# SSD decode-state update: feature-major x·dt, PE transposes of broadcast columns, and B applied as a per-partition scalar on VectorE

A Trainium2 kernel in raw Bass, reviewed for correctness before it was run.

## The reference

~~~python
import math
import jax, jax.numpy as jnp
from jax import lax
import numpy as np
D_MODEL = 1024
BATCH = 1
SEQ = 256
DEPTH = 2
DEC_BATCH = 8
DEC_SEQ = 1
PAST_LEN = 2048
PAGE_SIZE = 128
N_AB_LAYERS = (DEPTH + 1) // 2
N_C_LAYERS = DEPTH // 2
CHUNK = 64
GLA_HEADS = 4
GLA_DK = D_MODEL // 2 // GLA_HEADS
GLA_DV = D_MODEL // GLA_HEADS
GLA_KEY = GLA_HEADS * GLA_DK
GLA_VAL = GLA_HEADS * GLA_DV
GLA_RANK = 16
GLA_NORMALIZER = 16.0
SSD_INNER = D_MODEL
SSD_HEADDIM = 64
SSD_HEADS = SSD_INNER // SSD_HEADDIM
SSD_STATE = 128
SSD_GROUPS = 2
SSD_CONV = 4
SSD_CONV_DIM = SSD_INNER + 2 * SSD_GROUPS * SSD_STATE
HG_EXPAND = 128
HG_HEADS = D_MODEL // HG_EXPAND
HG_F = HG_HEADS * HG_EXPAND
HG_I = D_MODEL
HG_DI = HG_I // HG_HEADS
N_EXPERTS = 16
N_GROUPS = 4
EXPERTS_PER_GROUP = N_EXPERTS // N_GROUPS
TOP_K = 2
D_FF_EXPERT = 512
ALPHA = (2 * DEPTH) ** 0.25
BETA = (8 * DEPTH) ** -0.25
EPS = 1e-5
AB_SPLITS = (GLA_KEY, GLA_KEY, GLA_VAL, GLA_VAL, GLA_RANK, SSD_INNER, SSD_CONV_DIM, SSD_HEADS)
AB_IN = sum(AB_SPLITS)
C_SPLITS = (HG_F, HG_F, HG_I, HG_I)
C_IN = sum(C_SPLITS)
kernel_name = 'hybrid_gla_ssd_hgrn2_moe_step'
F32 = jnp.float32
def split_cols(a, sizes):
    offs = np.cumsum(sizes)[:-1].tolist()
    return jnp.split(a, offs, axis=-1)
def heads(a, h):
    return a.reshape(a.shape[:-1] + (h, -1))
def layer_norm(x, w, b):
    xf = x.astype(F32)
    mu = xf.mean(-1, keepdims=True)
    var = jnp.square(xf - mu).mean(-1, keepdims=True)
    return ((xf - mu) * lax.rsqrt(var + EPS) * w + b).astype(x.dtype)
def rms_norm(x, w):
    xf = x.astype(F32)
    return (xf * lax.rsqrt(jnp.mean(xf * xf, -1, keepdims=True) + EPS) * w).astype(x.dtype)
def chunked_gated_linear(q, k, v, g, s0, scalar_decay, out_dtype):
    bsz, L = q.shape[0], q.shape[1]
    C = min(CHUNK, L)
    n = -(-L // C)
    pad = n * C - L
    def prep(a):
        a = jnp.pad(a.astype(F32), [(0, 0), (0, pad)] + [(0, 0)] * (a.ndim - 2))
        a = a.reshape((bsz, n, C) + a.shape[2:])
        return jnp.moveaxis(a, 1, 0)
    qc, kc, vc, gc = prep(q), prep(k), prep(v), prep(g)
    causal = jnp.tril(jnp.ones((C, C), bool))
    def step(S, inp):
        qb, kb, vb, gb = inp
        G = jnp.cumsum(gb, axis=1)
        G_last = G[:, -1]
        if scalar_decay:
            diff = G[:, :, None, :] - G[:, None, :, :]
            decay = jnp.exp(jnp.where(causal[None, :, :, None], diff, -jnp.inf))
            scores = jnp.einsum('bthk,bshk->btsh', qb, kb) * decay
            q_dec = qb * jnp.exp(G)[..., None]
            k_dec = kb * jnp.exp(G_last[:, None] - G)[..., None]
            s_dec = jnp.exp(G_last)[..., None, None]
        else:
            diff = G[:, :, None] - G[:, None, :]
            decay = jnp.exp(jnp.where(causal[None, :, :, None, None], diff, -jnp.inf))
            scores = jnp.einsum('bthk,bshk,btshk->btsh', qb, kb, decay)
            q_dec = qb * jnp.exp(G)
            k_dec = kb * jnp.exp(G_last[:, None] - G)
            s_dec = jnp.exp(G_last)[..., None]
        o = jnp.einsum('btsh,bshv->bthv', scores, vb) + jnp.einsum('bthk,bhkv->bthv', q_dec, S)
        S = S * s_dec + jnp.einsum('bshk,bshv->bhkv', k_dec, vb)
        return S, o
    S, o = lax.scan(step, s0.astype(F32), (qc, kc, vc, gc))
    o = jnp.moveaxis(o, 0, 1).reshape((bsz, n * C) + o.shape[3:])[:, :L]
    return o.astype(out_dtype), S.astype(s0.dtype)
def causal_conv(xbc, buf, w, b):
    L = xbc.shape[1]
    xp = jnp.concatenate([buf.astype(xbc.dtype), xbc], axis=1)
    out = b
    for j in range(SSD_CONV):
        out = out + xp[:, j:j + L] * w[j]
    return jax.nn.silu(out), xp[:, L:]
def ab_mixer(x, s_gla, s_ssd, s_conv, w_in, w_gk2, b_gk2, gla_norm_w, conv_w, conv_b,
             dt_bias, a_log, d_skip, ssd_norm_w, w_out):
    bsz, L, _ = x.shape
    q, k, v, g_out, lr, z, xbc, dt = split_cols(x @ w_in, AB_SPLITS)
    gk = jax.nn.log_sigmoid((lr @ w_gk2 + b_gk2).astype(F32)) / GLA_NORMALIZER
    o_gla, s_gla = chunked_gated_linear(heads(q, GLA_HEADS) * GLA_DK ** -0.5, heads(k, GLA_HEADS),
                                        heads(v, GLA_HEADS), heads(gk, GLA_HEADS), s_gla, False, x.dtype)
    o_gla = (rms_norm(o_gla, gla_norm_w) * jax.nn.silu(heads(g_out, GLA_HEADS))).reshape(bsz, L, GLA_VAL)
    xbc, s_conv = causal_conv(xbc, s_conv, conv_w, conv_b)
    xs, Bm, Cm = split_cols(xbc, (SSD_INNER, SSD_GROUPS * SSD_STATE, SSD_GROUPS * SSD_STATE))
    xs = heads(xs, SSD_HEADS)
    rep = SSD_HEADS // SSD_GROUPS
    Bm = jnp.repeat(heads(Bm, SSD_GROUPS), rep, axis=2)
    Cm = jnp.repeat(heads(Cm, SSD_GROUPS), rep, axis=2)
    dt = jax.nn.softplus(dt.astype(F32) + dt_bias.astype(F32))
    A = -jnp.exp(a_log.astype(F32))
    y, s_ssd = chunked_gated_linear(Cm, Bm * dt[..., None], xs, dt * A, s_ssd, True, x.dtype)
    y = y + d_skip[:, None].astype(y.dtype) * xs
    yz = y.reshape(bsz, L, SSD_INNER) * jax.nn.silu(z)
    yz = rms_norm(heads(yz, SSD_GROUPS), ssd_norm_w.reshape(SSD_GROUPS, -1)).reshape(bsz, L, SSD_INNER)
    out = jnp.concatenate([o_gla, yz], axis=-1) @ w_out
    return out, s_gla, s_ssd, s_conv
def hgrn_mixer(x, s_hg, w_in, lb, norm_w, w_out):
    bsz, L, _ = x.shape
    q, f, i, g = split_cols(x @ w_in, C_SPLITS)
    q = jax.nn.silu(q)
    lb = lb.astype(F32)
    forget = lb + (1.0 - lb) * jax.nn.sigmoid(f.astype(F32))
    o, s_hg = chunked_gated_linear(heads(q, HG_HEADS), heads(1.0 - forget, HG_HEADS), heads(i, HG_HEADS),
                                   heads(jnp.log(forget), HG_HEADS), s_hg, False, x.dtype)
    o = (rms_norm(o, norm_w) * jax.nn.silu(heads(g, HG_HEADS))).reshape(bsz, L, HG_I)
    return o @ w_out, s_hg
def moe(h, router_w, router_bias, w_gate, w_up, w_down):
    bsz, L, D = h.shape
    t = h.reshape(-1, D)
    scores = jax.nn.sigmoid((t @ router_w).astype(F32))
    sel = scores + router_bias.astype(F32)
    grp = lax.top_k(sel.reshape(-1, N_GROUPS, EXPERTS_PER_GROUP), TOP_K)[0].sum(-1)
    best = jnp.argmax(grp, axis=-1)
    in_group = (jnp.arange(N_EXPERTS) // EXPERTS_PER_GROUP)[None, :] == best[:, None]
    _, idx = lax.top_k(jnp.where(in_group, sel, -jnp.inf), TOP_K)
    w = jnp.take_along_axis(scores, idx, axis=-1)
    w = w / w.sum(-1, keepdims=True)
    gates = (jax.nn.one_hot(idx, N_EXPERTS, dtype=F32) * w[..., None]).sum(1)
    y = jnp.zeros(t.shape, F32)
    for e in range(N_EXPERTS):
        he = jax.nn.silu(t @ w_gate[e]) * (t @ w_up[e])
        y = y + gates[:, e:e + 1] * (he @ w_down[e])
    return y.astype(h.dtype).reshape(bsz, L, D)
def trunk(x, st_gla, st_ssd, st_conv, st_hg, p, lbs):
    new_gla, new_ssd, new_conv, new_hg = [], [], [], []
    for layer in range(DEPTH):
        j = layer // 2
        if layer % 2 == 0:
            mix, sg, ss, sc = ab_mixer(x, st_gla[j], st_ssd[j], st_conv[j], p['w_in_ab'][j], p['w_gk2'][j],
                                       p['b_gk2'][j], p['gla_norm_w'][j], p['conv_w'][j], p['conv_b'][j],
                                       p['dt_bias'][j], p['a_log'][j], p['d_skip'][j], p['ssd_norm_w'][j],
                                       p['w_out_ab'][j])
            new_gla.append(sg)
            new_ssd.append(ss)
            new_conv.append(sc)
        else:
            mix, sh = hgrn_mixer(x, st_hg[j], p['w_in_c'][j], lbs[layer], p['hg_norm_w'][j], p['w_out_c'][j])
            new_hg.append(sh)
        x = layer_norm(ALPHA * x + mix, p['ln1_w'][layer], p['ln1_b'][layer])
        ff = moe(x, p['router_w'], p['router_bias'], p['w_gate'][layer], p['w_up'][layer], p['w_down'][layer])
        x = layer_norm(ALPHA * x + ff, p['ln2_w'][layer], p['ln2_b'][layer])
    return x, jnp.stack(new_gla), jnp.stack(new_ssd), jnp.stack(new_conv), jnp.stack(new_hg)
def setup_inputs(seed: int = 0) -> dict:
    key = jax.random.key(seed)
    ks = iter(jax.random.split(key, 40))
    def nrm(shape, scale):
        return jax.random.normal(next(ks), shape, F32) * scale
    ab_off = np.cumsum((0,) + AB_SPLITS)
    ab_scale = np.ones(AB_IN, np.float32)
    ab_scale[ab_off[2]:ab_off[3]] = BETA
    ab_scale[ab_off[6]:ab_off[6] + SSD_INNER] = BETA
    c_off = np.cumsum((0,) + C_SPLITS)
    c_scale = np.ones(C_IN, np.float32)
    c_scale[c_off[2]:c_off[3]] = BETA
    dt0 = jnp.exp(jax.random.uniform(next(ks), (N_AB_LAYERS, SSD_HEADS), F32, math.log(1e-3), math.log(1e-1)))
    dt_bias = dt0 + jnp.log(-jnp.expm1(-dt0))
    a_log = jnp.log(jax.random.uniform(next(ks), (N_AB_LAYERS, SSD_HEADS), F32, 1.0, 16.0))
    return {
        'x_prompt': nrm((BATCH, SEQ, D_MODEL), 1.0),
        'x_sample': nrm((DEC_BATCH, DEC_SEQ, D_MODEL), 1.0),
        'state_gla': nrm((N_AB_LAYERS, DEC_BATCH, GLA_HEADS, GLA_DK, GLA_DV), 1.0),
        'state_ssd': nrm((N_AB_LAYERS, DEC_BATCH, SSD_HEADS, SSD_STATE, SSD_HEADDIM), 0.5),
        'state_conv': nrm((N_AB_LAYERS, DEC_BATCH, SSD_CONV - 1, SSD_CONV_DIM), 1.0),
        'state_hgrn': nrm((N_C_LAYERS, DEC_BATCH, HG_HEADS, HG_EXPAND, HG_DI), 1.0),
        'w_in_ab': nrm((N_AB_LAYERS, D_MODEL, AB_IN), D_MODEL ** -0.5) * jnp.asarray(ab_scale),
        'w_gk2': nrm((N_AB_LAYERS, GLA_RANK, GLA_KEY), GLA_RANK ** -0.5),
        'b_gk2': nrm((N_AB_LAYERS, GLA_KEY), 0.1),
        'gla_norm_w': 1.0 + nrm((N_AB_LAYERS, GLA_DV), 0.02),
        'conv_w': nrm((N_AB_LAYERS, SSD_CONV, SSD_CONV_DIM), SSD_CONV ** -0.5),
        'conv_b': nrm((N_AB_LAYERS, SSD_CONV_DIM), 0.02),
        'dt_bias': dt_bias,
        'a_log': a_log,
        'd_skip': 1.0 + nrm((N_AB_LAYERS, SSD_HEADS), 0.02),
        'ssd_norm_w': 1.0 + nrm((N_AB_LAYERS, SSD_INNER), 0.02),
        'w_out_ab': nrm((N_AB_LAYERS, GLA_VAL + SSD_INNER, D_MODEL), (GLA_VAL + SSD_INNER) ** -0.5 * BETA),
        'w_in_c': nrm((N_C_LAYERS, D_MODEL, C_IN), D_MODEL ** -0.5) * jnp.asarray(c_scale),
        'lower_bounds': nrm((DEPTH, HG_F), 0.1),
        'hg_norm_w': 1.0 + nrm((N_C_LAYERS, HG_DI), 0.02),
        'w_out_c': nrm((N_C_LAYERS, HG_I, D_MODEL), HG_I ** -0.5 * BETA),
        'router_w': nrm((D_MODEL, N_EXPERTS), D_MODEL ** -0.5),
        'router_bias': nrm((N_EXPERTS,), 0.01),
        'w_gate': nrm((DEPTH, N_EXPERTS, D_MODEL, D_FF_EXPERT), D_MODEL ** -0.5),
        'w_up': nrm((DEPTH, N_EXPERTS, D_MODEL, D_FF_EXPERT), D_MODEL ** -0.5),
        'w_down': nrm((DEPTH, N_EXPERTS, D_FF_EXPERT, D_MODEL), D_FF_EXPERT ** -0.5 * BETA),
        'ln1_w': 1.0 + nrm((DEPTH, D_MODEL), 0.02),
        'ln1_b': nrm((DEPTH, D_MODEL), 0.02),
        'ln2_w': 1.0 + nrm((DEPTH, D_MODEL), 0.02),
        'ln2_b': nrm((DEPTH, D_MODEL), 0.02),
    }
def reference(x_prompt, x_sample, state_gla, state_ssd, state_conv, state_hgrn,
              w_in_ab, w_gk2, b_gk2, gla_norm_w, conv_w, conv_b, dt_bias, a_log, d_skip, ssd_norm_w, w_out_ab,
              w_in_c, lower_bounds, hg_norm_w, w_out_c,
              router_w, router_bias, w_gate, w_up, w_down,
              ln1_w, ln1_b, ln2_w, ln2_b):
    p = dict(w_in_ab=w_in_ab, w_gk2=w_gk2, b_gk2=b_gk2, gla_norm_w=gla_norm_w, conv_w=conv_w, conv_b=conv_b,
             dt_bias=dt_bias, a_log=a_log, d_skip=d_skip, ssd_norm_w=ssd_norm_w, w_out_ab=w_out_ab,
             w_in_c=w_in_c, hg_norm_w=hg_norm_w, w_out_c=w_out_c, router_w=router_w, router_bias=router_bias,
             w_gate=w_gate, w_up=w_up, w_down=w_down, ln1_w=ln1_w, ln1_b=ln1_b, ln2_w=ln2_w, ln2_b=ln2_b)
    lbs = jax.nn.softmax(lower_bounds.astype(F32), axis=0)
    lbs = jnp.cumsum(lbs, axis=0) - lbs[0]
    bp = x_prompt.shape[0]
    def zeros_like_state(s):
        return jnp.zeros((s.shape[0], bp) + s.shape[2:], x_prompt.dtype)
    y_prompt, gla_p, ssd_p, conv_p, hg_p = trunk(x_prompt, zeros_like_state(state_gla), zeros_like_state(state_ssd),
                                                 zeros_like_state(state_conv), zeros_like_state(state_hgrn), p, lbs)
    y_sample, gla_s, ssd_s, conv_s, hg_s = trunk(x_sample, state_gla, state_ssd, state_conv, state_hgrn, p, lbs)
    return (y_prompt, y_sample, gla_p, ssd_p, conv_p, hg_p, gla_s, ssd_s, conv_s, hg_s)
_drawn_inputs = setup_inputs
def setup_inputs(seed=0):
    import zlib
    import numpy as np
    out = dict(_drawn_inputs(seed))
    spreads = {}
    factors = {'gla_norm_w': 3.294, 'ssd_norm_w': 3.456, 'hg_norm_w': 3.36}
    for name, (base, spread) in spreads.items():
        noise = np.random.default_rng([zlib.crc32(name.encode()), seed]).standard_normal(out[name].shape)
        drawn = base * np.exp(spread * noise) if base else spread * noise
        out[name] = __import__('jax').numpy.asarray(drawn.astype(out[name].dtype))
    for name, factor in factors.items():
        out[name] = (out[name] * factor).astype(out[name].dtype)
    return out
~~~

## The kernel before

This version passed the check below.

Parts that the change does not touch are left out, as marked.

~~~python
import itertools
from contextlib import ExitStack
import concourse.bass as bass
from concourse import mybir
F32 = mybir.dt.float32
ALU = mybir.AluOpType
ACT = mybir.ActivationFunctionType
AX = mybir.AxisListType.X
P = 128
D = 1024
DC = D // P
NP = 256
NB = 8
T = NP + NB
DEPTH = 2
ALPHA = (2 * DEPTH) ** 0.25
EPS = 1e-5
C = 64
NC = NP // C
CS = 128
NCS = NP // CS
E_N, E_G, E_K, FF = 16, 4, 2, 512
SLOTS = 6
SLOT_W = 4096
HEAD_SCALE = 128 ** -0.5
SSD_HEADS = 16
CAP = 64
PCAP = CAP - NB
PLIM = PCAP
DR = 64
NORM_GLA, NORM_SSD, NORM_HG = 256, 512, 128
BIG = 1.0e30
V_BGK, V_GLAN, V_SSDN, V_LN1W, V_LN1B, V_LN2W, V_LN2B, V_HGN, V_LB = 0, 4, 6, 14, 30, 46, 62, 78, 79
V_N = 95
FORGET0, VAL0, OGATE0 = 8, 16, 24
C_AHEAD = [FORGET0 + h for h in range(8)] + [0, VAL0, 1, VAL0 + 1]
C_LATER = [c for h in (0, 2, 4) for c in (h + 2, VAL0 + h + 2, OGATE0 + h // 2, h + 3, VAL0 + h + 3)]
C_ORDER = C_AHEAD + C_LATER + [OGATE0 + h for h in range(3, 8)]
C_FEED = (2, 2, 1, 2, 2, 1, 2, 2, 0, 2, 2, 2)
C_POINTS = [12] + [(DC * 12 + sum(C_FEED) * h + at) // DC
                   for h in range(8) for at in (sum(C_FEED[:4]), sum(C_FEED[:7]), sum(C_FEED))]
ROUTER_W = 32
VEC_N = V_N + DC * ROUTER_W + E_N + 8
Q0, K0, VV0, G0, Z0, XS0, B0, C0 = 0, 4, 8, 16, 24, 32, 40, 42
AB_CHUNKS = 44
AB_ORDER = [Q0, K0, VV0, VV0 + 1, Q0 + 1, K0 + 1, VV0 + 2, VV0 + 3,
# ... lines 47 to 52 left out
AB_AHEAD, AB_GLA, AB_SSD = 6, 8, 32
HEAD_FEED = (4, 4, 4, 5, 4, 4, 4, 4, 4, 4, 4, 3)
HEAD_POINTS = (sum(HEAD_FEED[:4]), sum(HEAD_FEED[:7]), sum(HEAD_FEED))
AB_POINTS = [AB_GLA] + [(DC * AB_GLA + HEAD_POINTS[2] * h + at) // DC for h in range(4) for at in HEAD_POINTS]
GLA_FILLS = [AB_ORDER[AB_POINTS[k]:AB_POINTS[k + 1]] for k in range(12)]
CONV = [c for fills in GLA_FILLS for c in fills if c >= XS0]
CONV_AT = {(1, "first"): [0], (1, "scores"): [1], (1, "late"): [2], (2, "first"): [3], (2, "scores"): [4], (2, "late"): [5],
           (2, "end"): [6], (3, "first"): [7], (3, "scores"): [8], (3, "late"): [9]}
TANH_AT = {(1, 1): [0], (1, 2): [1, 2], (2, 1): [3], (2, 2): [4, 5], (3, 0): [6], (3, 1): [7], (3, 2): [8, 9]}
SILU_AT = {(2, "first"): [0, 1], (2, "scores"): [2], (2, "end"): [3], (3, "first"): [4, 5], (3, "late"): [6, 7]}
GATED = [c for c in AB_ORDER if G0 <= c < XS0]
# ... lines 64 to 67 left out
def trunk_program(nc, ins, outs):
# ... lines 69 to 71 left out
    with ExitStack() as ctx:
        def sb(name, shape, dt=F32):
            return ctx.enter_context(nc.sbuf_tensor(name, shape, dt))
        sems = {}
        def sem(name):
            if name not in sems:
                sems[name] = ctx.enter_context(nc.semaphore(name))
            return sems[name]
        bank = [ctx.enter_context(nc.psum_tensor(f"bank{i}", [P, 512], F32)) for i in range(8)]
        ring = sb("ring", [P, SLOTS, SLOT_W])
        xT = sb("xT", [P, DC, T])
        A = sb("A", [P, AB_CHUNKS, T])
        W = sb("W", [P, 10880])
# ... lines 85 to 119 left out
        EXTRA = Aflat[:, 7232:7232 + SLOT_W]
# ... lines 121 to 124 left out
        HALF = NB // 2
# ... lines 126 to 142 left out
        MOE_SLOTS = 3 * E_N
# ... lines 144 to 150 left out
        PLACE = [0, 1, 0, 1, 0, 1, 0, 1, 0, 1, 0, 2, 3, 4, 5, 2, 3, 1, 0]
# ... lines 152 to 154 left out
        EXTRA_FREE = {MOE0 + 6: ("out0_ready", 8), MOE1 + 2: ("heads_gated", 12)}
        NTH = [PLACE[:n + 1].count(PLACE[n]) for n in range(len(PLACE))]
        HALF_W = SLOT_W // 2
        IN_MOE = [MOE0 <= n < C_IN0 or n >= MOE1 for n in range(len(PLACE))]
        NTH_HALF = [sum(IN_MOE[m] and PLACE[m] == PLACE[n] for m in range(n + 1)) for n in range(len(PLACE))]
        FILLED = ("first_filled", "slot_filled")
        BEFORE = [max([m for m in range(n) if PLACE[m] == PLACE[n]], default=-1) for n in range(len(PLACE))]
# ... lines 162 to 164 left out
        PAIRS = E_N // 2
        GATHERS = PAIRS // 2
# ... lines 167 to 189 left out
        NORM_ADDS = {"act": (0, 2, 4, 6), "dve": (3, 5, 7), "pool": (1,)}
# ... lines 191 to 200 left out
        def back_bank(c):
            return bank[(2, 3, 6, 7)[c % 4]]
        def gathered(eng, copy, i, g):
            eng.wait_ge(sem("gather_ready"), 4 * g + (i + 1))
            copy(xg.rearrange("p e c s -> p c e s")[:, 2 * i:2 * i + 2, :, 0:PCAP],
# ... lines 206 to 210 left out
        MOE_READ = ("moe_gate", "moe_up", "moe_down")
# ... lines 212 to 312 left out
        Y = Aflat[:, 6208:7232]
        xtm = area(0, 2, D)
        WS = area(2048, 2, E_N, CAP)
        WS2 = area(4096, E_N, CAP)
        PT = area(5120, 8, T)
# ... lines 318 to 338 left out
        SC = area(6144, 2, NP)
        ST = W[:, 6656:8704].rearrange("p (i c v) -> p i c v", i=2, c=NC)
        HSQ = area(8704, 512)
        hms = sb("hms", [P, 2, 4])
        QS = area(9232, 2, NB)
        READ = area(9248, 512)
# ... lines 345 to 349 left out
        def tokens(layer, dv):
            flat = A[:, Z0:Z0 + 2, :].rearrange("p a t -> p (a t)")[:, 0:512] if layer == 0 else HSQ[:, 256:512]
            return flat.rearrange("p (i v) -> p i v", v=dv)
        every32 = ident[:, :].rearrange("p (q r) -> p q r", r=32)[:, :, 0]
        def c_copied(eng, chunk):
            eng.wait_ge(sem("in1_copied"), C_ORDER.index(chunk) + 1)
# ... lines 356 to 368 left out
        def half_ready(eng, n, half):
            eng.wait_ge(sem(f"{FILLED[half]}{PLACE[n]}"), 16 * (NTH[n] if half else NTH_HALF[n]))
        def slot_ready(eng, n):
            eng.wait_ge(sem(f"slot_filled{PLACE[n]}"), 16 * NTH[n])
        s_E = W[:, 0:2048].rearrange("p (c h t) -> p c h t", c=NCS, h=8)
        s_xdt = area(2048, NCS, 512)
        s_xw = area(3072, NCS, 512)
        s_btm = area(4096, NCS, P)
        s_g0 = area(4352, NCS, P)
        s_S = area(4608, NCS, 512)
        s_eg = area(5632, 512)
        s_yi = area(6144, 512)
        s_xdec = area(6656, 512)
        s_bdec = area(7168, P)
        s_bmask = area(7296, NB, P)
        s_read = area(8320, 2, 512)
        s_sq = area(9344, 4, T)
        s_tm = area(10400, 4, 16)
        s_w = area(10464, 2, 16)
        s_el = area(10496, 2, 16)
        s_dd = area(10528, 16)
        s_egd = area(10544, NB, 16)
        dtT_rows = sb("dtT", [P, 3, T])
        dtT = dtT_rows[0:16]
        @block.gpsimd
        def _(pool):
            st = Steps(pool, "pool_steps")
            st.add(pool.memset(ident[:, :], 0.0))
            st.add(pool.memset(ones[:, :], 1.0))
            st.add(pool.memset(mean_ones[:, :], 1.0 / D))
            st.add(pool.memset(causal[:, :], 1.0))
            st.add(pool.memset(strict[:, :], 1.0))
            st.add(pool.memset(eps_col[:, :], EPS))
# ... lines 402 to 409 left out
            st.add(pool.tensor_copy(iota[:, :], over_iota.bitcast(mybir.dt.int32)))
            st.add(pool.affine_select(out=ident[:, :], in_=ident[:, :], compare_op=ALU.not_equal, fill=1.0, base=0,
                                      pattern=[[-1, P]], channel_multiplier=1))
            st.add(pool.affine_select(out=causal[:, :], in_=causal[:, :], compare_op=ALU.is_ge, fill=0.0, base=0,
# ... lines 414 to 424 left out
            st.settle()
            st.add(pool.memset(dtT_rows[:, :, :], 0.0))
            st.settle()
            pool.sem_inc(sem("consts_made"), 1)
# ... lines 429 to 470 left out
            def decay_ssd(h):
# ... lines 472 to 475 left out
                for b in range(HALF * half, HALF * (half + 1)):
                    s = ssd_state(g, b)
                    st.add(pool.tensor_tensor(s, s, s_egd[:, b, 8 * g:8 * g + 8].rearrange("p (h o) -> p h o", o=1)
                                              .to_broadcast([P, 8, 64]), ALU.mult))
                st.settle()
            def store_states(n0, heads, dst, name):
                for i in range(2):
                    pool.dma_start(dst[i], place_of(n0 + i)).then_inc(sem(name), 16)
            pool.wait_ge(sem("vectors_loaded"), 32)
            st.run(pool.tensor_scalar(glan_half[:, :], cols[:, V_GLAN:V_GLAN + 2], 0.5, None, ALU.mult))
            pool.dma_start(conv_old, state_conv[0, :, 1:3]).then_inc(sem("conv_stored"), 16)
            for h in range(4):
                decay_ssd(h)
                store_prompt_state(0, h, 256, gla_p)
            gate_head_gla(0)
            prompt_states_stored(4)
            stage_end(pool, 1)
            st.add(pool.memset(s_xdec[:, :], 0.0))
            st.add(pool.memset(s_bmask[:, :, :], 0.0))
            st.settle()
            pool.sem_inc(sem("ssd_rows_cleared"), 1)
            store_states(GLA_ST0, 4, gla_s, "gla_stored")
            gate_head_gla(1)
            for g in range(2):
                gate_z(4 * g, 4 * g + 4)
                if g == 0:
                    gate_head_gla(2)
                    gate_head_gla(3)
                    pool.wait_ge(sem("conv_done"), len(CONV))
                    pool.dma_start(conv_rows, convout).then_inc(sem("conv_stored"), 16)
                pool.wait_ge(sem("ssd_prompt_state"), g + 1)
                pool.dma_start(ssd_p[g], s_S[:, 1, :]).then_inc(sem("ssd_p_stored"), 16)
            pool.wait_ge(sem("ssd_state_used"), 2)
# ... lines 509 to 546 left out
        def _(pe):
# ... lines 548 to 585 left out
            def gated_heads(layer, nh, dv, qa, ka, va, v_ready, between, fill, tail=lambda: None):
                H0, J = 4 * layer, dv // P
                per = 512 // dv
                F = NB // per
                F0 = 16 * layer
                def turn_v(h):
# ... lines 592 to 595 left out
                    for c in range(NC):
                        for j in range(J):
                            tr = pe.transpose(bank[c // per][0:C, (c % per) * dv + j * P:(c % per) * dv + (j + 1) * P],
                                              va(h, j)[:, c * C:(c + 1) * C], ident[:, :])
                    tr.then_inc(sem("heads_v_turned"), 1)
                def scores(h):
                    hb, n = head_area(h), H0 + h
# ... lines 603 to 611 left out
                    for c in range(NC):
                        s = slice(c * C, (c + 1) * C)
                        tr = pe.transpose(bank[3][0:C, c * P:(c + 1) * P], hb["EL"][:, s], ident[:, :])
                    tr.then_inc(sem("heads_k_turned"), 1)
                def update(h):
                    hb = head_area(h)
# ... lines 618 to 622 left out
                def decode(h, q):
                    for i in quarters(layer, q):
                        if i >= 1:
                            pe.wait_ge(sem("heads_dec_updated"), F0 + F * h + i)
                        for b in range(per * i, per * (i + 1)):
                            for j in range(J):
                                tr = pe.transpose(dec_update(b, dv)[:, j * P:(j + 1) * P],
                                                  va(h, j)[:, NP + b:NP + b + 1].to_broadcast([P, P]), ident[:, :])
                        tr.then_inc(sem("heads_dec_spread"), 1)
                def outputs(h):
                    hb, n = head_area(h), H0 + h
# ... lines 634 to 663 left out
                def turn_out(h):
# ... lines 665 to 671 left out
                    for j in range(J):
                        for i in range(2):
                            tr = pe.transpose(bank[5][:, j * NP + i * P:j * NP + (i + 1) * P],
                                              tokens(layer, dv)[:, i, j * P:(j + 1) * P], ident[:, :])
                    tr.then_inc(sem("heads_out_turned"), 1)
                turn_v(0)
                if layer == 0:
# ... lines 679 to 704 left out
                        update(h + 1)
                    fill(h, 10)
                    fill(h, 11)
                tail()
                turn_out(nh - 1)
            def decays_token_major():
                pe.wait_ge(sem("dt_steps"), 2)
                t = bank[6]
                for c in range(NCS):
                    s = slice(c * CS, (c + 1) * CS)
                    pe.transpose(t[:, 16 * c:16 * c + 16], dtT[:, 1, s], ident[0:16, 0:16])
                    pe.transpose(t[:, 32 + 16 * c:48 + 16 * c], dtT[:, 0, s], ident[0:16, 0:16])
                pe.transpose(t[0:NB, 64:80], dtT[:, 0, NP:T], ident[0:16, 0:16])
                for c in range(NCS):
                    pe.matmul(t[:, 80 + 16 * c:96 + 16 * c],
                              dtT[:, 1, (c + 1) * CS - 1:(c + 1) * CS].to_broadcast([16, P]), ident[0:16, 0:16],
                              start=True, stop=True)
                for b in range(NB):
                    mm = pe.matmul(t[:, 112 + 16 * b:128 + 16 * b],
                                   dtT[:, 2, NP + b:NP + b + 1].to_broadcast([16, P]), ident[0:16, 0:16],
                                   start=True, stop=True)
                mm.then_inc(sem("tm_steps"), 1)
                feed(12)
                pe.wait_ge(sem("tm_steps"), 2)
            gated_heads(0, 4, 256, lambda h: A[:, Q0 + h, :], lambda h: A[:, K0 + h, :],
                        lambda h, j: A[:, VV0 + 2 * h + j, :],
                        lambda h: chunk_copied(pe, Q0 + h, K0 + h, VV0 + 2 * h, VV0 + 2 * h + 1),
                        decays_token_major, feed_head)
            stage_end(pe, 1)
            for g in range(2):
                BT, CT = A[:, B0 + g, :], A[:, C0 + g, :]
                pe.wait_ge(sem("conv_silu"), max(CONV.index(c) for c in (B0 + g, C0 + g, XS0 + 4 * g + 3)) + 1)
                if g == 1:
                    pe.wait_ge(sem("ssd_outputs_read"), 1)
                for c in range(NCS):
                    s = slice(c * CS, (c + 1) * CS)
                    pe.transpose(bank[4][:, 256 + c * P:256 + (c + 1) * P], BT[:, s], ident[:, :])
                pe.transpose(bank[7][0:NB, 0:P], BT[:, NP:T], ident[:, :])
                for c in range(NCS):
                    s = slice(c * CS, (c + 1) * CS)
                    for j in range(4):
                        pe.transpose(bank[1 + c][:, j * P:(j + 1) * P], A[:, XS0 + 4 * g + j, s], ident[:, :])
                for j in range(4):
                    pe.transpose(bank[3][0:NB, j * P:(j + 1) * P], A[:, XS0 + 4 * g + j, NP:T], ident[:, :])
                for c in range(NCS):
                    s = slice(c * CS, (c + 1) * CS)
                    mm = pe.matmul(bank[4][:, c * P:(c + 1) * P], BT[:, s], CT[:, s], start=True, stop=True)
                mm.then_inc(sem("ssd_turned"), 1)
                def spread_g(pr):
                    for i in range(2):
                        h = 8 * g + 2 * pr + i
                        mm = pe.matmul(spread_bank(pr)[:, i * NP:(i + 1) * NP],
                                       ident[:, h:h + 1].to_broadcast([P, P]), dtT_rows[:, 1, 0:NP],
                                       start=True, stop=True)
                    mm.then_inc(sem("gbc_ready"), 1)
                def square_sums(of):
                    pe.wait_ge(sem("ssd_squared"), of + 1)
                    for j in range(4):
                        mm = pe.matmul(bank[3][:, 0:T], ones[:, :], s_sq[:, j, :], start=(j == 0), stop=(j == 3))
                    mm.then_inc(sem("ssd_square_sums"), 1)
                def decode_updates(b0):
                    for b in range(b0, b0 + 4):
                        if b >= 2:
                            pe.wait_ge(sem("ssd_dec_updated"), NB * g + b - 1)
                        pe.matmul(bank[7 - 2 * (b % 2)][:, :], s_bmask[:, b, :], s_xdec[:, :], start=True, stop=True
                                  ).then_inc(sem("ssd_dec_ready"), 1)
                        feed(3)
                spread_g(0)
                feed(8)
                pe.wait_ge(sem("ssd_btm_copied"), g + 1)
                pe.wait_ge(sem("ssd_tm_copied"), g + 1)
                spread_g(1)
                feed(4)
                spread_g(2)
                feed(4)
                pe.wait_ge(sem("ssd_diffs"), 4 * g + 1)
                decode_updates(0)
                pe.wait_ge(sem("ssd_diffs"), 4 * g + 2)
# ... lines 783 to 785 left out
                decode_updates(4)
                pe.wait_ge(sem("ssd_dec_updated"), NB * (g + 1))
                pe.matmul(bank[7][:, :], s_btm[:, 0, :], s_xw[:, 0, :], start=True, stop=True).then_inc(
                    sem("ssd_update_ready"), 1)
                for j in range(4):
                    h = 8 * g + 2 * j
                    for i in range(2):
                        mm = pe.matmul(bank[5][64 * i:64 * i + 64, j * P:(j + 1) * P],
                                       ident[:, h + i:h + i + 1].to_broadcast([P, 64]), dtT_rows[:, 2, CS:NP],
                                       start=True, stop=True)
                mm.then_inc(sem("eg_steps"), 1)
                feed(4)
                pe.wait_ge(sem("ssd_scores"), 2 * g + 2)
                for j in range(4):
                    for c in range(NCS):
                        for i in range(2):
                            hh = 2 * j + i
                            mm = pe.matmul(bank[1 + j // 2][64 * i:64 * i + 64,
                                                            (j % 2) * NP + c * CS:(j % 2) * NP + (c + 1) * CS],
                                           s_xdt[:, c, hh * 64:(hh + 1) * 64], s_E[:, c, hh, :], start=True, stop=True)
                pe.wait_ge(sem("ssd_state0"), g + 1)
                pe.matmul(bank[7][:, :], s_btm[:, 1, :], s_xw[:, 1, :], start=True, stop=True).then_inc(
                    sem("ssd_update_ready"), 1)
                if g == 1:
# ... lines 810 to 870 left out
            def experts(n0, layer):
# ... lines 872 to 878 left out
                def turn_tokens(i):
                    b, c0 = i // 2, 4 * (i % 2)
                    for c in range(c0, c0 + 4):
                        tr = pe.transpose(bank[4 + i][:, (c % 4) * P:(c % 4 + 1) * P],
                                          xT[:, c, b * P:(b + 1) * P], ident[:, :])
                    tr.then_inc(sem("xtm_turned"), 1)
                turn_tokens(0)
                pe.wait_ge(sem("moe_logits"), 3 * layer + 2)
# ... lines 887 to 933 left out
                def turn_hidden(p):
                    pe.wait_ge(sem("moe_hidden"), p + 2)
                    for f in range(4):
                        tr = pe.transpose(bank[0][:, f * P:(f + 1) * P], hid[:, f * P:(f + 1) * P], ident[:, :])
                    tr.then_inc(sem("moe_turned"), 1)
                def down(pair, p):
                    for i in range(2):
# ... lines 941 to 953 left out
                def scatter(pair, p, half):
                    for i in range(2):
                        pe.wait_ge(sem(f"y_copied{i}"), p + 2)
                    for c in range(4 * half, 4 * half + 4):
                        if DC * p + c > 3:
                            pe.wait_ge(sem("moe_added"), DC * p + c - 3)
                        pe.matmul(back_bank(c)[:, 0:T], Y[:, c * P:(c + 1) * P], PT[:, pair, :],
                                  start=True, stop=True).then_inc(sem("moe_back"), 1)
                def turn_weights(q0):
                    for q in range(q0, q0 + 4):
# ... lines 964 to 968 left out
                        pe.transpose(bank[4 + q % 4][:, NP:T], WS2[0:NB, 2 * q:2 * q + 2, :].rearrange("p e s -> p (e s)"),
                                     ident[0:NB, 0:NB]).then_inc(sem("pt_turned"), 1)
                pe.wait_ge(sem("moe_slots"), 2 * layer + 1)
                pe.wait_ge(sem("xtm_copied"), 4 * (layer + 1))
# ... lines 973 to 997 left out
                with pe.If(flag > 0):
                    pe.wait_ge(sem("over_gates"), 3 * layer + 1)
                    for b in range(2):
                        tr = pe.transpose(bank[7][0:16, b * P:(b + 1) * P], rt[:, 6, b, :], ident[:, :])
                    tr.then_inc(sem("over_gates"), 1)
                    with pe.Fori(0, E_N) as e:
                        x = E0 + e
                        pe.wait_ge(sem("over_sel"), 3 * x + 1)
                        pe.wait_ge(sem("over_gates"), 3 * layer + 3)
                        pe.matmul(bank[6][:, 0:NP], osel, ogT, start=True, stop=True).then_inc(sem("over_sel"), 1)
                        for i in range(2):
                            pe.wait_ge(sem(f"over_filled{i}"), 16 * x + 16)
# ... lines 1010 to 1099 left out
        def _(act):
# ... lines 1101 to 1128 left out
            def dt_exp():
                act.wait_ge(sem("dt_steps"), 1)
                act.activation(dtT[:, 2, :], dtT[:, 1, :], ACT.Exp).then_inc(sem("dt_steps"), 1)
            def take_ab(m):
                c = AB_ORDER[m]
                act.wait_ge(sem("in0_ready"), m + 1)
                if c in GATED:
# ... lines 1136 to 1140 left out
                    act.activation(gate_tanh(c), ab_bank(m)[:, 0:T], ACT.Tanh, scale=0.5).then_inc(sem("in0_tanh"), 1)
                act.copy(A[:, c, :], ab_bank(m)[:, 0:T]).then_inc(sem("in0_copied"), 1)
            def conv_tanh(which):
                for i in which:
# ... lines 1145 to 1168 left out
            def gated_heads(layer, nh, dv, between, fill, late_fill):
# ... lines 1170 to 1179 left out
                def copy_k(h):
                    hb = head_area(h)
                    act.wait_ge(sem("heads_k_turned"), (H0 + h) + 1)
                    act.copy(hb["ktm"][0:C, :, :], bank[3][0:C, :].rearrange("p (c k) -> p c k", k=P)).then_inc(
                        sem("heads_kv_copied"), 1)
                def squares(h):
# ... lines 1186 to 1198 left out
                def place_out(h):
                    o0 = VV0 + 2 * h if layer == 0 else 16 + h
                    act.wait_ge(sem("heads_out_turned"), H0 + h + 1)
                    act.copy(A[:, o0:o0 + J, 0:NP], bank[5][:, 0:J * NP].rearrange("p (j t) -> p j t", j=J)).then_inc(
                        sem("heads_out_placed"), 1)
                def decay_states(h):
# ... lines 1205 to 1230 left out
                    late = late_fill(h)
                    next(late)
                    squares(h)
                    next(late)
                    roots(h)
                    next(late)
                place_out(nh - 1)
                act.wait_ge(sem("heads_out_placed"), H0 + nh)
            def copy_decays():
                act.wait_ge(sem("tm_steps"), 1)
                t = bank[6]
                st.add(act.copy(s_tm[:, :, :], t[:, 0:64].rearrange("p (a h) -> p a h", h=16)))
                st.add(act.copy(s_dd[0:NB, :], t[0:NB, 64:80]))
                st.add(act.copy(s_el[:, :, :], t[:, 80:112].rearrange("p (a h) -> p a h", h=16)))
                st.add(act.copy(s_egd[:, :, :], t[:, 112:240].rearrange("p (a h) -> p a h", h=16)))
                st.settle()
                act.sem_inc(sem("tm_steps"), 1)
                take_ab(6)
                take_ab(7)
            gated_heads(0, 4, 256, copy_decays, fill_ab, late_ab)
            stage_end(act, 1)
            act.wait_ge(sem("w_steps"), 1)
            st.add(act.activation(s_w[:, :, :], s_w[:, :, :], ACT.Exp))
            st.add(act.activation(s_el[:, :, :], s_el[:, :, :], ACT.Exp))
            st.settle()
            act.sem_inc(sem("w_steps"), 1)
            for g in range(2):
                act.wait_ge(sem("ssd_turned"), g + 1)
                st.add(act.copy(s_bdec[0:NB, :], bank[7][0:NB, 0:P]))
                st.add(act.copy(s_btm[:, :, :], bank[4][:, 256:512].rearrange("p (c k) -> p c k", k=P)))
                st.settle()
                act.sem_inc(sem("ssd_btm_copied"), 1)
                m0 = AB_SSD + 6 * g
                take_ab(m0)
                for pr in range(4):
                    act.wait_ge(sem("ssd_diffs"), 4 * g + pr + 1)
                    for c in range(NCS):
                        e = s_E[:, c, 2 * pr:2 * pr + 2, :]
                        st.add(act.activation(e, e, ACT.Exp))
                    if pr in (0, 2):
                        take_ab(m0 + 1 + pr // 2)
# ... lines 1272 to 1277 left out
                act.wait_ge(sem("ssd_update_ready"), 2 * g + 1)
                st.run(act.copy(s_S[:, 0, :], bank[7][:, :]))
                act.sem_inc(sem("ssd_state0"), 1)
                act.wait_ge(sem("eg_steps"), 2 * g + 1)
                st.run(act.copy(s_eg[:, :], bank[5][:, :]))
                act.sem_inc(sem("eg_steps"), 1)
                for i in range(2):
                    act.wait_ge(sem("ssd_reads_ready"), 2 * g + i + 1)
                    act.copy(s_read[:, i, :], bank[5 + 2 * i][:, :]).then_inc(sem("ssd_reads_copied"), 1)
                    if i == 0:
                        take_ab(m0 + 5)
                act.wait_ge(sem("ssd_gated"), g + 1)
                st.run(act.activation(s_sq[:, :, :], A[:, XS0 + 4 * g:XS0 + 4 * g + 4, :], ACT.Square,
                                      scale=NORM_SSD ** -0.5))
                act.sem_inc(sem("ssd_squared"), 1)
# ... lines 1293 to 1313 left out
            def experts(layer):
                E0 = E_N * layer
                act.wait_ge(sem("moe_logits"), 3 * layer + 1)
                act.copy(logits4, bank[2][:, 0:T]).then_inc(sem("moe_logits"), 1)
                act.wait_ge(sem("moe_logits"), 3 * layer + 3)
                st.add(act.activation(score[:, 0:2, :], bank[2][:, 288:320].rearrange("p (b e) -> p b e", b=2), ACT.Sigmoid))
# ... lines 1320 to 1323 left out
                for i in range(4):
                    act.wait_ge(sem("xtm_turned"), 4 * layer + i + 1)
                    act.copy(xtm[:, i // 2, (i % 2) * 512:(i % 2 + 1) * 512], bank[4 + i][:, :]).then_inc(
                        sem("xtm_copied"), 1)
                act.activation(xacc[:, :, :], xT[:, :, :], ACT.Copy, scale=ALPHA).then_inc(sem("moe_residual"), 1)
# ... lines 1329 to 1335 left out
                def turned(p):
                    act.wait_ge(sem("moe_turned"), p + 1)
                    act.copy(hT, bank[0][:, :]).then_inc(sem("hT_copied"), 1)
                def copies(pair, p):
                    if pair % 2 == 1 and pair + 1 < PAIRS:
                        for i in (0, 2):
                            gathered(act, act.copy, i, GATHERS * layer + pair // 2 + 1)
                    act.wait_ge(sem("moe_down"), 2 * p + 1)
                    act.copy(Y[:, 0:512], bank[4][:, :]).then_inc(sem("y_copied0"), 1)
                def weights_turned(q0):
                    for q in range(q0, q0 + 4):
                        act.wait_ge(sem("pt_turned"), 8 * layer + q + 1)
                        act.copy(PT[:, q, :], bank[4 + q % 4][:, 0:T]).then_inc(sem("pt_copied"), 1)
                L0 = PAIRS * layer
                silu(L0)
# ... lines 1351 to 1360 left out
                with act.If(flag > 0):
                    with act.Fori(0, E_N) as e:
                        x = E0 + e
                        act.wait_ge(sem("over_sel"), 3 * x + 2)
                        act.wait_ge(sem("over_hidden"), 4 * x + 2)
                        act.copy(ogb, bank[6][:, 0:NP]).then_inc(sem("over_sel"), 1)
                        for f in range(4):
                            act.wait_ge(sem("over_gu"), 4 * x + f + 1)
# ... lines 1369 to 1409 left out
        def _(dve):
# ... lines 1411 to 1417 left out
            dve.wait_ge(sem("small_loaded"), 16)
            dve.tensor_scalar(dtT[:, 0, :], bank[6][0:16, 0:T], small[:, 0:1], None, ALU.add).then_inc(sem("small_copied"), 1)
            dve.wait_ge(sem("vectors_loaded"), 32)
            dve.tensor_tensor(lbc[:, 2, :], cols[:, V_LB + 8:V_LB + 16], cols[:, V_LB:V_LB + 8], ALU.subtract
# ... lines 1422 to 1476 left out
            def gated_heads(layer, nh, dv, qa, ka, ga, oa, scale, q_ready, fill):
                H0, J = 4 * layer, dv // P
                per = 512 // dv
                F = NB // per
# ... lines 1481 to 1597 left out
            dve.wait_ge(sem("w_steps"), 2)
            st.run(dve.tensor_tensor(s_w[:, :, :], s_w[:, :, :], s_tm[:, 2:4, :], ALU.mult))
            for g in range(2):
                hs = slice(8 * g, 8 * g + 8)
                def per_head(a, n, w=64):
                    return a.rearrange("p (h o) -> p h o", o=1).to_broadcast([n, 8, w])
                h8 = lambda t: t.rearrange("p (h v) -> p h v", h=8)
                dve.wait_ge(sem("ssd_turned"), g + 1)
                for c in range(NCS):
                    xp = h8(bank[1 + c][:, :])
                    st.add(dve.tensor_tensor(h8(s_xdt[:, c, :]), xp, per_head(s_tm[:, 2 + c, hs], P), ALU.mult))
                    st.add(dve.tensor_tensor(h8(s_xw[:, c, :]), xp, per_head(s_w[:, c, hs], P), ALU.mult))
                dve.wait_ge(sem("ssd_rows_cleared"), 1)
                st.add(dve.tensor_tensor(h8(s_xdec[0:NB, :]), h8(bank[3][0:NB, :]), per_head(s_dd[0:NB, hs], NB), ALU.mult))
                dve.wait_ge(sem("ssd_btm_copied"), g + 1)
                st.add(dve.tensor_tensor(s_g0[:, :, :], bank[4][:, 0:256].rearrange("p (c t) -> p c t", t=P),
                                         causal[:, :].rearrange("p (o t) -> p o t", o=1).to_broadcast([P, NCS, P]), ALU.mult))
                st.add(dve.tensor_tensor(
                    s_bmask[0:NB, :, :], s_bdec[0:NB, :].rearrange("p (o k) -> p o k", o=1).to_broadcast([NB, NB, P]),
                    ident[0:NB, 0:NB].rearrange("p (b o) -> p b o", o=1).to_broadcast([NB, NB, P]), ALU.mult))
                st.settle()
                dve.sem_inc(sem("ssd_tm_copied"), 1)
                def sums_read(of):
                    dve.wait_ge(sem("ssd_square_sums"), of + 1)
                    st.run(dve.tensor_scalar(gkg[:, of, :], bank[3][:, 0:T], EPS, None, ALU.add))
                    dve.sem_inc(sem("ssd_normed"), 1)
                def distances(pr):
                    dve.wait_ge(sem("gbc_ready"), 4 * g + pr + 1)
                    for i in range(2):
                        for c in range(NCS):
                            hh = 2 * pr + i
                            st.add(dve.tensor_scalar(s_E[:, c, hh, :], spread_bank(pr)[:, i * NP + c * CS:i * NP + (c + 1) * CS],
                                                     s_tm[:, c, 8 * g + hh:8 * g + hh + 1], 0.0, ALU.subtract, ALU.min))
                    st.settle()
                    dve.sem_inc(sem("ssd_diffs"), 1)
                steps = itertools.chain(conv_steps(10), conv_steps(11)) if g == 0 else iter(())
                def decode_states(b0):
                    for b in range(b0, b0 + 4):
                        dve.wait_ge(sem("ssd_dec_ready"), NB * g + b + 1)
                        s = ssd_state(g, b)
                        dve.tensor_tensor(s, s, h8(bank[7 - 2 * (b % 2)][:, :]), ALU.add).then_inc(sem("ssd_dec_updated"), 1)
                        if b != 3:
                            next(steps, None)
                        if g == 0 and b in (5, 6):
                            conv_silu(b + 3)
                distances(0)
                distances(1)
                distances(2)
                decode_states(0)
                distances(3)
                decode_states(4)
                if g == 0:
                    conv_silu(10)
# ... lines 1651 to 1654 left out
                for c in range(NCS):
                    st.run(dve.tensor_tensor(s_E[:, c, :, :], s_E[:, c, :, :],
                                             s_g0[:, c, :].rearrange("p (o t) -> p o t", o=1).to_broadcast([P, 8, P]), ALU.mult))
                    dve.sem_inc(sem("ssd_scores"), 1)
                dve.wait_ge(sem("ssd_state0"), g + 1)
                if g == 1:
                    dve.wait_ge(sem("ssd_p_stored"), 16)
                st.run(dve.tensor_tensor(h8(s_S[:, 1, :]), h8(s_S[:, 0, :]), per_head(s_el[:, 1, hs], P), ALU.mult))
                dve.wait_ge(sem("ssd_update_ready"), 2 * g + 2)
                st.run(dve.tensor_tensor(s_S[:, 1, :], s_S[:, 1, :], bank[7][:, :], ALU.add))
# ... lines 1665 to 1668 left out
                for j in range(4):
                    y = A[:, XS0 + 4 * g + j, :]
                    st.add(dve.scalar_tensor_tensor(y[:, 0:NP], y[:, 0:NP], dskip[:, 4 * g + j:4 * g + j + 1],
                                                    bank[1 + j // 2][:, (j % 2) * NP:(j % 2 + 1) * NP], ALU.mult, ALU.add))
                dve.wait_ge(sem("ssd_state_used"), g + 1)
                for j in range(4):
                    y = A[:, XS0 + 4 * g + j, :]
                    st.add(dve.scalar_tensor_tensor(y[:, NP:T], y[:, NP:T], dskip[:, 4 * g + j:4 * g + j + 1],
                                                    bank[4][:, 256 + j * NB:256 + (j + 1) * NB], ALU.mult, ALU.add))
# ... lines 1678 to 1811 left out
            def experts(layer):
# ... lines 1813 to 1847 left out
                with dve.If(flag > 0):
# ... lines 1849 to 1851 left out
                    with dve.Fori(0, E_N) as e:
                        x = E0 + e
                        dve.tensor_copy(osel, ident[0:16, bass.ds(e, 1)].to_broadcast([16, P])).then_inc(sem("over_sel"), 1)
                        dve.wait_ge(sem("over_sel"), 3 * x + 3)
                        for f in range(4):
# ... lines 1857 to 1901 left out
_OUTS = {"y": (128, 8, 264), "gla_p": (1, 1, 4, 128, 256), "ssd_p": (2, 128, 512), "conv_rows": (128, 12, 11),
         "hg_p": (1, 1, 8, 128, 128), "gla_s": (2, 128, 4096), "ssd_s": (2, 128, 4096), "conv_old": (8, 2, 1536),
         "hg_s": (2, 128, 4096)}
def kernel(**inputs):
# ... lines 1906 to 1947 left out
    for name, a in laid.items():
        a = np.ascontiguousarray(a)
        arrays[f"in_{name}"] = a
        ins.append(nc.dram_tensor(f"in_{name}", a.shape, mybir.dt.from_np(a.dtype), kind="ExternalInput").ap())
    for name, shape in _OUTS.items():
        outs.append(nc.dram_tensor(f"out_{name}", shape, F32, kind="ExternalOutput").ap())
# ... lines 1954 to 1964 left out
~~~

## The change

The single-token SSD update adds B ⊗ (x·dt) to each decode state. The earlier form built a masked B and a token-major x·dt with zeroed rows, then ran one contraction per sequence. The new form keeps x·dt feature-major in `s_xdec`. PE transposes each broadcast column so that every partition holds the x row, and VectorE multiplies by B and adds the state in one `scalar_tensor_tensor`. This removes the two row clears, the B mask, several small transposes and the `ssd_rows_cleared` handshake, at the cost of a small per-feature dt table, `s_dtf`, made with the other decays.

~~~diff
--- before.py
+++ after.py
@@ -377,17 +377,15 @@
         s_g0 = area(4352, NCS, P)
         s_S = area(4608, NCS, 512)
         s_eg = area(5632, 512)
         s_yi = area(6144, 512)
-        s_xdec = area(6656, 512)
-        s_bdec = area(7168, P)
-        s_bmask = area(7296, NB, P)
+        s_xdec = area(6656, 4, NB)
+        s_dtf = area(10808, 8, NB)
         s_read = area(8320, 2, 512)
         s_sq = area(9344, 4, T)
         s_tm = area(10400, 4, 16)
         s_w = area(10464, 2, 16)
         s_el = area(10496, 2, 16)
-        s_dd = area(10528, 16)
         s_egd = area(10544, NB, 16)
         dtT_rows = sb("dtT", [P, 3, T])
         dtT = dtT_rows[0:16]
         @block.gpsimd
@@ -489,12 +487,8 @@
                 store_prompt_state(0, h, 256, gla_p)
             gate_head_gla(0)
             prompt_states_stored(4)
             stage_end(pool, 1)
-            st.add(pool.memset(s_xdec[:, :], 0.0))
-            st.add(pool.memset(s_bmask[:, :, :], 0.0))
-            st.settle()
-            pool.sem_inc(sem("ssd_rows_cleared"), 1)
             store_states(GLA_ST0, 4, gla_s, "gla_stored")
             gate_head_gla(1)
             for g in range(2):
                 gate_z(4 * g, 4 * g + 4)
@@ -713,9 +707,13 @@
                 for c in range(NCS):
                     s = slice(c * CS, (c + 1) * CS)
                     pe.transpose(t[:, 16 * c:16 * c + 16], dtT[:, 1, s], ident[0:16, 0:16])
                     pe.transpose(t[:, 32 + 16 * c:48 + 16 * c], dtT[:, 0, s], ident[0:16, 0:16])
-                pe.transpose(t[0:NB, 64:80], dtT[:, 0, NP:T], ident[0:16, 0:16])
+                for j in range(8):
+                    for i in range(2):
+                        pe.matmul(t[64 * i:64 * i + 64, 240 + NB * j:240 + NB * (j + 1)],
+                                  ident[:, 2 * j + i:2 * j + i + 1].to_broadcast([P, 64]), dtT_rows[:, 0, NP:T],
+                                  start=True, stop=True)
                 for c in range(NCS):
                     pe.matmul(t[:, 80 + 16 * c:96 + 16 * c],
                               dtT[:, 1, (c + 1) * CS - 1:(c + 1) * CS].to_broadcast([16, P]), ident[0:16, 0:16],
                               start=True, stop=True)
@@ -738,15 +736,12 @@
                     pe.wait_ge(sem("ssd_outputs_read"), 1)
                 for c in range(NCS):
                     s = slice(c * CS, (c + 1) * CS)
                     pe.transpose(bank[4][:, 256 + c * P:256 + (c + 1) * P], BT[:, s], ident[:, :])
-                pe.transpose(bank[7][0:NB, 0:P], BT[:, NP:T], ident[:, :])
                 for c in range(NCS):
                     s = slice(c * CS, (c + 1) * CS)
                     for j in range(4):
                         pe.transpose(bank[1 + c][:, j * P:(j + 1) * P], A[:, XS0 + 4 * g + j, s], ident[:, :])
-                for j in range(4):
-                    pe.transpose(bank[3][0:NB, j * P:(j + 1) * P], A[:, XS0 + 4 * g + j, NP:T], ident[:, :])
                 for c in range(NCS):
                     s = slice(c * CS, (c + 1) * CS)
                     mm = pe.matmul(bank[4][:, c * P:(c + 1) * P], BT[:, s], CT[:, s], start=True, stop=True)
                 mm.then_inc(sem("ssd_turned"), 1)
@@ -765,10 +760,12 @@
                 def decode_updates(b0):
                     for b in range(b0, b0 + 4):
                         if b >= 2:
                             pe.wait_ge(sem("ssd_dec_updated"), NB * g + b - 1)
-                        pe.matmul(bank[7 - 2 * (b % 2)][:, :], s_bmask[:, b, :], s_xdec[:, :], start=True, stop=True
-                                  ).then_inc(sem("ssd_dec_ready"), 1)
+                        for j in range(4):
+                            tr = pe.transpose(bank[7 - 2 * (b % 2)][:, j * P:(j + 1) * P],
+                                              s_xdec[:, j, b:b + 1].to_broadcast([P, P]), ident[:, :])
+                        tr.then_inc(sem("ssd_dec_ready"), 1)
                         feed(3)
                 spread_g(0)
                 feed(8)
                 pe.wait_ge(sem("ssd_btm_copied"), g + 1)
@@ -1239,9 +1236,9 @@
             def copy_decays():
                 act.wait_ge(sem("tm_steps"), 1)
                 t = bank[6]
                 st.add(act.copy(s_tm[:, :, :], t[:, 0:64].rearrange("p (a h) -> p a h", h=16)))
-                st.add(act.copy(s_dd[0:NB, :], t[0:NB, 64:80]))
+                st.add(act.copy(s_dtf, t[:, 240:240 + 8 * NB].rearrange("p (j b) -> p j b", b=NB)))
                 st.add(act.copy(s_el[:, :, :], t[:, 80:112].rearrange("p (a h) -> p a h", h=16)))
                 st.add(act.copy(s_egd[:, :, :], t[:, 112:240].rearrange("p (a h) -> p a h", h=16)))
                 st.settle()
                 act.sem_inc(sem("tm_steps"), 1)
@@ -1255,9 +1252,8 @@
             st.settle()
             act.sem_inc(sem("w_steps"), 1)
             for g in range(2):
                 act.wait_ge(sem("ssd_turned"), g + 1)
-                st.add(act.copy(s_bdec[0:NB, :], bank[7][0:NB, 0:P]))
                 st.add(act.copy(s_btm[:, :, :], bank[4][:, 256:512].rearrange("p (c k) -> p c k", k=P)))
                 st.settle()
                 act.sem_inc(sem("ssd_btm_copied"), 1)
                 m0 = AB_SSD + 6 * g
@@ -1606,16 +1602,12 @@
                 for c in range(NCS):
                     xp = h8(bank[1 + c][:, :])
                     st.add(dve.tensor_tensor(h8(s_xdt[:, c, :]), xp, per_head(s_tm[:, 2 + c, hs], P), ALU.mult))
                     st.add(dve.tensor_tensor(h8(s_xw[:, c, :]), xp, per_head(s_w[:, c, hs], P), ALU.mult))
-                dve.wait_ge(sem("ssd_rows_cleared"), 1)
-                st.add(dve.tensor_tensor(h8(s_xdec[0:NB, :]), h8(bank[3][0:NB, :]), per_head(s_dd[0:NB, hs], NB), ALU.mult))
+                st.add(dve.tensor_tensor(s_xdec, A[:, XS0 + 4 * g:XS0 + 4 * g + 4, NP:T], s_dtf[:, 4 * g:4 * g + 4, :], ALU.mult))
                 dve.wait_ge(sem("ssd_btm_copied"), g + 1)
                 st.add(dve.tensor_tensor(s_g0[:, :, :], bank[4][:, 0:256].rearrange("p (c t) -> p c t", t=P),
                                          causal[:, :].rearrange("p (o t) -> p o t", o=1).to_broadcast([P, NCS, P]), ALU.mult))
-                st.add(dve.tensor_tensor(
-                    s_bmask[0:NB, :, :], s_bdec[0:NB, :].rearrange("p (o k) -> p o k", o=1).to_broadcast([NB, NB, P]),
-                    ident[0:NB, 0:NB].rearrange("p (b o) -> p b o", o=1).to_broadcast([NB, NB, P]), ALU.mult))
                 st.settle()
                 dve.sem_inc(sem("ssd_tm_copied"), 1)
                 def sums_read(of):
                     dve.wait_ge(sem("ssd_square_sums"), of + 1)
@@ -1634,9 +1626,10 @@
                 def decode_states(b0):
                     for b in range(b0, b0 + 4):
                         dve.wait_ge(sem("ssd_dec_ready"), NB * g + b + 1)
                         s = ssd_state(g, b)
-                        dve.tensor_tensor(s, s, h8(bank[7 - 2 * (b % 2)][:, :]), ALU.add).then_inc(sem("ssd_dec_updated"), 1)
+                        dve.scalar_tensor_tensor(s, h8(bank[7 - 2 * (b % 2)][:, :]), A[:, B0 + g, NP + b:NP + b + 1], s,
+                                                 ALU.mult, ALU.add).then_inc(sem("ssd_dec_updated"), 1)
                         if b != 3:
                             next(steps, None)
                         if g == 0 and b in (5, 6):
                             conv_silu(b + 3)
~~~

## The check

The check is the build for the chip, then a run in the instruction-level simulator with its race detector on. The run must end, and the outputs must be finite and agree with the reference within bounds. The ways it can end:

A. it passes
B. a data race: two accesses to the same memory (SBUF, PSUM or DRAM) that nothing orders, a PSUM bank conflict among them
C. a semaphore race: a wait that different increments can meet, or an increment or clear that is not ordered with a wait and can change what the wait sees
D. deadlock or hang: instructions wait on each other for ever, whether the build finds the cycle, the simulator stops, or the run times out
E. NaN or inf turns up in an output or on the way
F. wrong values: finite, but they differ from the reference by more than the check allows
G. a read of memory that was never written or still holds another tile's data, or an access out of bounds
H. the build refuses the kernel: no space, an operand or instruction that the hardware rules do not allow, or a check of the builder such as low-precision accumulation
I. the chip stops the program with an error

## The review, before the run

**dt table, PE side.** Each matmul selects row `2 * j + i` of `dtT_rows[:, 0, NP:T]` into partitions `64*i..64*i+63`. Eight j times two i fill all 128 partitions of columns 240..303. The decays before it end at 112+128=240, and the bank holds 512, so nothing overlaps. Every matmul is its own start/stop group, so cleared written-bits cost nothing.

The contraction now reads partitions 16..127 of `dtT_rows` earlier than `spread_g` did. They are zero from `pool.memset(dtT_rows[:, :, :], 0.0)`. DVE's write of `dtT[:, 0, :]` overlaps that same memset and must follow it. PE's `wait_ge(sem("dt_steps"), 2)` follows DVE's write, so the order holds transitively and no NaN enters. A 64-row output fed by a broadcast identity column is already used for `bank[5]`.

**dt table, ACT side.** The copy waits for `tm_steps` 1, set by the last PE matmul. It is settled before the second increment, exactly as `s_dd` was. `s_dtf` occupies W 10808..10871 of 10880 columns, clear of `s_egd`, which ends at 10672. It must survive the rest of the gated heads. No visible area of that stage reaches it, but the omitted definitions cannot all be checked.

**`s_xdec`.** All three operands are [128, 4, 8]. Feature p of chunk j belongs to head 8g+2j+p//64, which matches `s_dtf[:, 4 * g:4 * g + 4, :]`. DVE reads x after `ssd_turned`; PE raised that only after the `conv_silu` wait that already covered these chunks. PE reads the result after `ssd_tm_copied` ≥ g+1. The g=1 overwrite waits for `ssd_turned` 2, which PE issues after all g=0 transposes.

**Dropped handshake.** `s_xdec` at 6656 reuses the `ST` area, which pool-issued stores read. `ssd_rows_cleared` also placed DVE after the pool's `decay_ssd`. What remains is `stage_end`. The earlier pool memset overwrote `ST` directly after `stage_end(pool, 1)` with no other wait, and that version passed the race detector. So `stage_end` has to make one engine wait for the others. Pool reaches it only after its settled decays and `prompt_states_stored(4)`. No visible wait on the removed semaphore remains.

**Banks 7 and 5.** Four transposes fill 4×128=512 columns, and the last one increments `ssd_dec_ready`. That is eight increments per group against waits up to NB*g+b+1. Reuse waits for `NB * g + b - 1` updates, meaning b−2 has been read. PE completes in order, so one increment covers all four writes, as the GLA `decode` already assumes. The removed writes to banks 3 and 7 only shorten the list of users. In g=1 the first write to bank 7 now comes later than before.

**State update.** The transpose gives out[n, v] = xdec[v]. `scalar_tensor_tensor` computes bank·B + s in the argument order the kernel uses for `dskip`. B is `A[:, B0 + g, NP + b:NP + b + 1]`, one value per state row n. Column 128j+64i+v matches the (h v) state layout. Only one tensor input is in PSUM, which the Trainium skill's PSUM page requires of VectorE. Both SBUF operands start at partition 0.

**Late reads of B.** B chunks 40 and 41 (Aflat 10560..11087) lie inside `EXTRA` (7232..11327). That refill waits for `out0_ready` 8, which needs both groups gated, after every decode update.

**Deadlock.** PE still waits for `ssd_btm_copied` and `ssd_tm_copied`. DVE has lost one wait and gained none, so no new cycle appears.

**Numerics.** The same fp32 product is formed, without the sum over zero rows. For one token, B·dt·x is what the reference adds.

Least trust: the W hole at 10808 for `s_dtf`, because part of the area map is not shown.

Chances: A 87%, B 5%, C 0.5%, D 1%, E 0.5%, F 3%, G 1%, H 2%, I 0%.

Forecast: A.

## The result

The version passed the check. It also gave the right result on a Trainium2 chip.

## An earlier try

An earlier version of this change gave wrong values:

~~~text
output 0 (1, 256, 1024): relative error 5.289e-06 (under 2e-2 is asked for); farthest at (0, 70, 381): -0.7862854599952698 for -0.7863176465034485
output 1 (8, 1, 1024): relative error 6.052e-01 (under 2e-2 is asked for); farthest at (4, 0, 785): -1.3171360492706299 for 1.1001112461090088
output 2 (1, 1, 4, 128, 256): relative error 2.453e-06 (under 2e-2 is asked for); farthest at (0, 0, 0, 47, 189): -4.249747276306152 for -4.249778747558594
output 3 (1, 1, 16, 128, 64): relative error 4.421e-06 (under 2e-2 is asked for); farthest at (0, 0, 0, 113, 56): 1.253699541091919 for 1.2537113428115845
output 4 (1, 1, 3, 1536): relative error 5.951e-07 (under 2e-2 is asked for); farthest at (0, 0, 2, 1269): 2.8505945205688477 for 2.850600242614746
output 5 (1, 1, 8, 128, 128): relative error 4.519e-06 (under 2e-2 is asked for); farthest at (0, 0, 5, 89, 34): 0.49270614981651306 for 0.4927116930484772
output 6 (1, 8, 4, 128, 256): relative error 2.930e-07 (under 2e-2 is asked for); farthest at (0, 3, 1, 83, 180): -6.456560134887695 for -6.456553936004639
[cut]
~~~

From that version to this one:

~~~diff
--- before.py
+++ after.py
@@ -373,19 +373,19 @@
         s_E = W[:, 0:2048].rearrange("p (c h t) -> p c h t", c=NCS, h=8)
         s_xdt = area(2048, NCS, 512)
         s_xw = area(3072, NCS, 512)
         s_btm = area(4096, NCS, P)
         s_g0 = area(4352, NCS, P)
         s_S = area(4608, NCS, 512)
         s_eg = area(5632, 512)
         s_yi = area(6144, 512)
         s_xdec = area(6656, 4, NB)
-        s_dtf = area(6720, 8, NB)
+        s_dtf = area(10808, 8, NB)
         s_read = area(8320, 2, 512)
         s_sq = area(9344, 4, T)
         s_tm = area(10400, 4, 16)
         s_w = area(10464, 2, 16)
         s_el = area(10496, 2, 16)
         s_egd = area(10544, NB, 16)
         dtT_rows = sb("dtT", [P, 3, T])
         dtT = dtT_rows[0:16]
         @block.gpsimd
~~~

## Why

The earlier try decides the riskiest place. It differs from this version in one line: `s_dtf = area(6720, 8, NB)` became `s_dtf = area(10808, 8, NB)`. The earlier one gave output 1 a relative error of 6.052e-01, and this one passes. The address alone separates right from wrong, and the arithmetic agrees in both.

**Why 6720 fails.** The table covers 64 columns, so the earlier place was 6720..6783. That lies inside `ST = W[:, 6656:8704]`. With two `i` and four `c` it is columns 64..127 of the first 256-wide block. ACT writes the table in `copy_decays`, which is passed into `gated_heads(0, ...)`. DVE reads it only in the SSD stage. By its place in the area list `ST` belongs to the gated heads, the rest of which run between those two moments.

The lines that write `ST` are left out, so its naming as the overwriter rests on the layout. The errors fit. `s_dtf` feeds only the decode x·dt, and output 1 is wrong while outputs 0, 2, 3, 4, 5 and 6 are within about 1e-5. The later outputs are cut off.

**Why `s_xdec` may stay at 6656.** It lies in the same region, but DVE first writes it in the SSD stage, after the heads. The whole life of a table, from its first write to its last read, and not the stage of the reader alone, decides which region it can use. `s_dd`, which `s_dtf` replaces, stood at 10528, beyond `ST`.

**Why 10808 holds.** The table covers 10808..10871 of 10880 columns, after `s_egd`, which ends at 10672. The write is ordered before the read: ACT settles the copy in `copy_decays` and only later raises `w_steps`. DVE passes `dve.wait_ge(sem("w_steps"), 2)` before it enters the group loop.

**The dropped clears.** The earlier kernel put zeros in unused rows because its contraction covered all 128 partitions. The new operand `s_xdec` is fully written, [128, 4, 8], and the mask is gone. No reader of uncleared rows remains, so `ssd_rows_cleared` has no duty there. Besides DVE's wait on `ssd_turned`, `stage_end` stands between earlier users of 6656..6687 and DVE's write. Its body is left out; the passing race detector supports it.

**The two banks.** Trip b writes bank 7 or 5. From b = 2 on, PE waits for `NB * g + b - 1` updates, which means DVE has read trip b−2. One increment follows four transposes, and matmuls complete in order. An increment on each transpose would release DVE after the first 128 columns (not run).

**The formula.** Every partition n holds the x·dt row, and the scalar is B at row n, so bank·B + s is the outer product added to the state. Chunk j and partition p give head 8g+2j+p//64, which is how PE filled the table. A swapped i and j in the identity column would give finite wrong values, as in the earlier try (not run).

The evidence does not settle which trip overwrote the old table, nor whether left-out areas come close to 10808.

## On a chip

A simulator pass can leave open faults that depend on real timing. Here the version also gave the right result on a Trainium2 chip, so for that run the point is closed; this rests on the stated result.

## The review in hindsight

The forecast was right. The step that decided it was asking how long `s_dtf` must live: "It must survive the rest of the gated heads". The review also placed it at 10808..10871, clear of `s_egd`, and named "the W hole at 10808 for `s_dtf`" as the place of least trust. The earlier try failed in exactly this respect, with the table at 6720.

The review noticed that `s_xdec` at 6656 reuses the `ST` area. It did not draw the contrast that explains the choice of address: `s_xdec` is born after the heads and may lie there, while `s_dtf` is born during them and may not. That is an omission, not an error.

On `stage_end`, the review argued from the earlier memsets in the same region, which passed the race detector. That is sound inference from a version that ran, since the body is left out.

## What to carry to other kernels

When a scratch table replaces another, compare its life from first write to last read with every overlay of the same columns, not only with the tables of the stage that reads it. A table made early for a later stage must avoid every area that is live when it is written or that is written before its last read, the rest of the stage that makes it included. The race detector need not report such an overlap: the earlier try here ended with finite wrong values. The set of wrong outputs can point to the data: here output 1 wrong and the prompt outputs right fit a table that only decode reads.
